# A change to a kernel

A Trainium2 kernel in raw Bass. Each change is traced through the code before it is run; then its result is given, and at the end why.

## The inputs

From the reference program:

~~~python
D_MODEL = 1024
BATCH = 1
SEQ = 256
DEPTH = 1
D_MIX = D_MODEL
MLA_HEADS = 8
MLA_NOPE = 64
MLA_ROPE = 32
MLA_V = 64
MLA_Q_RANK = 384
MLA_KV_RANK = 256
ROPE_BASE = 10000.0
MOBA_HEADS = 8
MOBA_HEAD_DIM = 64
MOBA_BLOCK = 256
MOBA_TOPK = 3
Q_BLOCK = 128
D_FF = 2816
FFN_RES = 0.5
EPS = 1e-6
NEG_INF = -1e30
IN_SPLITS = (MLA_Q_RANK, MLA_KV_RANK, MLA_ROPE,
             MOBA_HEADS * MOBA_HEAD_DIM, MOBA_HEADS * MOBA_HEAD_DIM, MOBA_HEADS * MOBA_HEAD_DIM)
D_IN = sum(IN_SPLITS)
D_CAT = MLA_HEADS * MLA_V + MOBA_HEADS * MOBA_HEAD_DIM
DEPTH_2 = 2
CHUNK = 64
N_MIXERS = 4
NORM_EPS = 1e-6
PLE_DIM = 256
SSD_D_INNER = 2 * D_MODEL
SSD_HEAD_DIM = 64
SSD_HEADS = SSD_D_INNER // SSD_HEAD_DIM
SSD_GROUPS = 4
SSD_HEADS_PER_GROUP = SSD_HEADS // SSD_GROUPS
SSD_STATE = 128
SSD_CONV = 4
SSD_CONV_DIM = SSD_D_INNER + 2 * SSD_GROUPS * SSD_STATE
SSD_IN_DIM = SSD_D_INNER + SSD_CONV_DIM + SSD_HEADS
RET_HEADS = 4
RET_QK_DIM = D_MODEL // RET_HEADS
DIFF_HEADS = 8
def setup_inputs(seed=0):
    out = dict(first_inputs(seed))
    for name, value in second_inputs(seed + 1).items():
        if name != "x":
            out[name + "_2"] = value
    return out
def setup_inputs(seed=0):
    import zlib
    import numpy as np
    out = dict(_drawn_inputs(seed))
    spreads = {}
    factors = {'ffn1_norm': 4.05,
     'mix_norm': 4.4,
     'mla_q_norm': 8.0,
     'mla_kv_norm': 8.0,
     'ffn2_norm': 5.013,
     'ffn_norm_2': 5.385,
     'ple_norm_2': 5.606,
     'ret_norm_2': 3.23}
    for name, (base, spread) in spreads.items():
        noise = np.random.default_rng([zlib.crc32(name.encode()), seed]).standard_normal(out[name].shape)
        drawn = base * np.exp(spread * noise) if base else spread * noise
        out[name] = __import__('jax').numpy.asarray(drawn.astype(out[name].dtype))
    for name, factor in factors.items():
        out[name] = (out[name] * factor).astype(out[name].dtype)
    return out
~~~

## The kernel

This version passes the check below. Parts that the changes do not touch are left out, as marked.

~~~python
from contextlib import ExitStack
import numpy as np
import concourse.bass as bass
from concourse import mybir
ALU = mybir.AluOpType
ACT = mybir.ActivationFunctionType
AX_X = mybir.AxisListType.X
F32 = mybir.dt.float32
F32R = mybir.dt.float32r
I32 = mybir.dt.int32
U32 = mybir.dt.uint32
P = 128
S = 256
NT = S // P
D = 1024
KD = D // P
# ... lines 17 to 19 left out
BANK = 512
FF = 2816
PAIRS = FF // (2 * P)
UNIT = 2048
RING = 4
HIGHS = 3
AHEAD = 2
Q_RANK, KV_RANK, ROPE, HALF = 384, 256, 32, 16
NOPE, VD, HD, HEADS = 64, 64, 64, 8
QK = NOPE + ROPE
LATENT = Q_RANK + KV_RANK + ROPE
# ... lines 31 to 36 stand in the diff
SSD_RING = 4
TURN_BANKS = ((0, 1, 6, 7, 2, 3, 4, 5), (4, 5, 6, 7, 0, 1, 2, 3))
CONV_DIM = DI + 2 * SSD_GROUPS * P
CONV_PAIRS = CONV_DIM // (2 * P)
X_PAIRS = DI // (2 * P)
GROUP = DI // SSD_GROUPS
# ... lines 43 to 45 left out
for head in range(SSD_HEADS):
    if step < SSD_GROUPS * KD and head - 1 not in Z_DONE_AT:
        Z_STEP_OF_HEAD[head] = step
        step += 1
        if step % KD == 0:
            Z_DONE_AT[head] = step // KD - 1
assert step == SSD_GROUPS * KD
# ... lines 53 to 57 left out
ROWS = NT * PEER_HEADS
DIAGS = 4
EARLY_HEADS = 3
EARLY_ROWS = 8
HEAD_AT = {3: 4, 4: 20, 5: 36, 6: 52, 7: 68}
HEAD_SLOTS = KD
PROJ_AT, PROJ_SLOTS = 92, 8
PAIRS_APART = 5
C_ID, C_TRI, C_STRI = 0, 128, 256
# ... lines 67 to 77 left out
(N_FFN1, N_MIX, N_FFN2, N_FINAL1, N_SSD, N_PEER0, N_PLE0, N_RET, N_PEER1, N_PLE1, N_FINAL) = range(11)
T_OF = {n: i for i, n in enumerate((N_FFN1, N_MIX, N_FFN2, N_SSD, N_PEER0, N_PLE0, N_RET, N_PEER1, N_PLE1))}
ROW_OF = {n: i for i, n in enumerate((N_FINAL1, N_PEER0, N_PEER1, N_FINAL))}
(E_FFN1, E_MIX, E_FFN2, E_SSD, E_RET) = range(5)
BUSY_BEFORE = {N_FFN1: 6, N_MIX: 3, N_FFN2: 3, N_SSD: 10, N_PEER0: 0, N_PEER1: 0}
WHOLE_NO = {n: i for i, n in enumerate(BUSY_BEFORE)}
TURN_BANK = 4
TILE_NO = {(n, t): NT * i + t for i, n in enumerate((N_PLE0, N_RET, N_PLE1)) for t in range(NT)}
TILE_BANKS = {N_PLE0: ((0, 1), (2, 3)), N_RET: ((4, 6), (5, 7)), N_PLE1: ((0, 1), (2, 3))}
HALF_KD = KD // 2
# ... lines 88 to 91 left out
U_FFN = 3 * PAIRS
U_MIX = 3 + 4 + 2 + 2 + 1 + 4
# ... lines 94 to 98 left out
A_MIX = A_FFN1 + U_FFN
A_FFN2 = A_MIX + U_MIX
# ... lines 101 to 103 left out
A_RET = A_PLE0 + U_PLE
# ... lines 105 to 138 left out
def build(nc, x, pos_row, pos_col, consts_d, ret_consts_d, vecs_d, gains_d, gain_cols_d, wide_d, units_d, conv_d, pt_d, uv0, uv1, out):
    with ExitStack() as ctx:
# ... lines 141 to 148 left out
        bank = [ctx.enter_context(nc.psum_tensor(f"bank{i}", [P, BANK], F32)) for i in range(8)]
        h = sb("h", [P, NT, D])
        xn = sb("xn", [P, NT, D])
        xT = (sb("xT_hi", [P, KD, S], F32R),
# ... lines 153 to 157 left out
        warm = sb("warm", [P, N_FINAL + 3])
# ... lines 159 to 170 left out
        ident = consts[:, C_ID:C_ID + P]
# ... lines 172 to 202 left out
        qT = arena[:, after_ffn:after_ffn + HEADS * S].rearrange("p (h s) -> p h s", s=S)
        attn = region([at[0]], "attn", NT, D)
        cT = parts(at, "cT", 5, S)
# ... lines 206 to 212 left out
        kT = region(at, "kT", HEADS, S)
# ... lines 214 to 217 left out
        turns = region(at, "turns", NT, HALF)
# ... lines 219 to 315 left out
        lw_loaded = [sem(f"lw_loaded{i}") for i in range(RING)]
        lw_used = sem("lw_used")
# ... lines 318 to 323 left out
        stored = sem("stored")
# ... lines 325 to 334 left out
        first_tile = sem("first_tile")
# ... lines 336 to 353 left out
        cT_done = sem("cT_done")
        cT_act = sem("cT_act")
        cT_dve = sem("cT_dve")
        q_act = sem("q_act")
        kv_act = sem("kv_act")
        q_roped = sem("q_roped")
        k_built = sem("k_built")
        qkT_done = sem("qkT_done")
        qkT_act = sem("qkT_act")
        qkT_dve = sem("qkT_dve")
# ... lines 364 to 370 left out
        attn_ready = sem("attn_ready")
        catT_done = sem("catT_done")
        catT_act = sem("catT_act")
        catT_dve = sem("catT_dve")
# ... lines 375 to 449 left out
        def _(sp):
            def load_unit(u, slot, stored=0):
                sp.dma_start(lw[:, slot, :], units_d[u + stored]).then_inc(lw_loaded[slot], 16)
            for t in range(NT):
                sp.dma_start(h[:, t, :], x[t * P:(t + 1) * P]).then_inc(x_loaded[t], 16)
            for u in range(RING):
                if u == 1:
                    sp.wait_ge(x_loaded[NT - 1], 16)
# ... lines 458 to 471 stand in the diff
                    load_units(A_RET, A_RET + 8, 8)
                    load_units(A_RET + 8, A_RET + 16, -8)
                    loaded = A_RET + 16
                load_units(loaded, first)
                sp.wait_ge(row_landed[SLOTS - 2], 16 * (layer + 1) * (ROWS * TOPK // SLOTS))
                loaded = first
            load_units(loaded, UNITS)
            for t in range(NT):
                sp.wait_ge(normed, 2 * N_FINAL + t + 1)
                sp.dma_start(out[t * P:(t + 1) * P], xn[:, t, :]).then_inc(stored, 16)
            sp.wait_ge(stored, NT * 16)
        @block.gpsimd
        def _(pool):
            def gathers(layer):
# ... lines 486 to 504 left out
                with pool.Fori(0, ROWS // 2 - 1) as i:
# ... lines 506 to 532 left out
        def _(act):
# ... lines 534 to 538 left out
            def copy(o, i):
                return nc.scalar.activation(o, i, ACT.Copy)
            units_split = [0]
            def high_part(u, i=0):
                no = SPLIT_NO[u]
                act.wait_ge(lw_loaded[u % RING], i * (12 // RING * 16) + 16 * (u // RING + 1))
                if no >= HIGHS:
                    act.wait_ge(lw_used, i * 12 + (SPLIT_UNITS[no - HIGHS] + 1))
                if u == A_FFN1 and i == 0:
                    half = UNIT // 2
                    copy(w_hi[:, 0, 0:half], lw[:, 0, 0:half]).then_inc(first_hi, 1)
                    copy(w_hi[:, 0, half:], lw[:, 0, half:]).then_inc(hi_ready, 1)
                    return
                copy(w_hi[:, no % HIGHS, :], lw[:, u % RING, :]).then_inc(hi_ready, 1)
            def split(last):
                for u in range(units_split[0], min(last, UNITS)):
                    if u not in WHOLE:
                        high_part(u)
                units_split[0] = max(units_split[0], min(last, UNITS))
            def multiplied(n, ahead=AHEAD):
                split(n + ahead)
                act.wait_ge(lw_used, n)
# ... lines 561 to 564 left out
            def norm(n, ahead=0):
# ... lines 566 to 579 left out
                if n in T_OF:
                    for b in range(4):
                        act.wait_ge(turned, 4 * WHOLE_NO[n] + b + 1)
                        for e in range(2):
                            k = 2 * b + e
                            ins = nc.scalar.activation(xT[0][:, k, :], bank[TURN_BANK + b][:, e * S:(e + 1) * S], ACT.Identity,
                                                       scale=gain_col[:, T_OF[n], k:k + 1])
                        ins.then_inc(xT_act, 1)
            def sigmoid_table(i):
                nc.scalar.activation(warm[:, i:i + 1], ident[:, 0:1], ACT.Sigmoid)
# ... lines 590 to 594 left out
            def high_tile(n, t, ks=range(KD)):
                for k in ks:
                    half, at = k // HALF_KD, k % HALF_KD
                    if at == 0:
                        act.wait_ge(tile_turned, 2 * TILE_NO[n, t] + half + 1)
                    ins = nc.scalar.activation(xT[0][:, k, t * P:(t + 1) * P], bank[TILE_BANKS[n][t][half]][:, at * P:(at + 1) * P],
# ... lines 601 to 603 left out
            def ffn(f):
                first = (A_FFN1, A_FFN2)[f]
                def silu(j, i=0):
                    act.wait_ge(lw_used, i * 12 + (first + (3 * j + 1 if j else 2)))
# ... lines 608 to 622 left out
            def angles():
                act.wait_ge(ang_ready, 1)
                nc.scalar.activation(sin[:, :, :], ang[:, :, :], ACT.Sin)
                nc.scalar.activation(cos[:, :, :], ang[:, :, :], ACT.Sin, scale=0.5).then_inc(sin_ready, 1)
            def attention():
# ... lines 628 to 637 stand in the diff
                    for t in range(NT):
                        if c or t:
# ... lines 640 to 653 stand in the diff
                        copy(q[:, t, 4 * c:4 * c + 4, :], bank[(5, 6, 7, 2)[2 * t + c]][:, 0:4 * QK].rearrange("p (h c) -> p h c", c=QK)).then_inc(q_act, 1)
                multiplied(A_MIX + 12)
                for t in range(NT):
                    for c in range(2):
# ... lines 658 to 667 stand in the diff
                        act.wait_ge(pT_done, g - SOFT_RING + 1)
                    slot = g % SOFT_RING
                    nc.scalar.activation(prob[:, slot, 0:P], sbias[:, slot, 0:P], ACT.Exp, bias=nmax[:, slot, 0:1],
                                         accum_out=psum_of[:, 0, g:g + 1])
                    nc.scalar.activation(prob[:, slot, P:], sbias[:, slot, P:], ACT.Exp, bias=nmax[:, slot, 1:2],
                                         accum_out=psum_of[:, 1, g:g + 1]).then_inc(p_ready, 1)
                def probT_copy(g):
# ... lines 675 to 677 left out
                    copy(probT[:, g % SOFT_RING, :], bank[2 + g % 2][:, 0:TRI]).then_inc(pT_ready, 1)
                split(A_MIX + 15)
                for g in range(2 * HEADS + 1):
                    if g < 2 * HEADS:
                        exps_of(g)
                    if g >= 1:
# ... lines 684 to 690 stand in the diff
                nc.scalar.activation(grt[:, :, g:g + 1], gms[:, :, g:g + 1], ACT.Sqrt).then_inc(grp_root, 1)
            def group_turn(m):
                dst = (yT, roT)[m]
                for i in range(8):
                    act.wait_ge(yT_done, 8 * m + i + 1)
                    copy(dst[0][:, 2 * i:2 * i + 2, :], bank[TURN_BANKS[m][i]][:, :].rearrange("p (k s) -> p k s", s=S)).then_inc(yT_act, 1)
# ... lines 697 to 699 left out
            def ssd():
                act.wait_ge(vecs_loaded, 16)
                nc.scalar.activation(ssd_a[:, :], vecs[:, V_ALOG:V_ALOG + SSD_HEADS], ACT.Exp)
                multiplied(A_SSD + 2)
                copy(dt_turned[0:SSD_HEADS, :], bank[6][0:SSD_HEADS, 0:S]).then_inc(dt_moved, 1)
                act.wait_ge(dt_abs, 1)
                nc.scalar.activation(dts[:, 2], dts[:, 1], ACT.Exp, scale=-1.0).then_inc(dt_exp, 1)
                act.wait_ge(dt_one, 1)
                nc.scalar.activation(dts[:, 4], dts[:, 3], ACT.Ln).then_inc(dt_log, 1)
                def first_tap(i):
                    multiplied(A_SSD + 1 + i + 1)
# ... lines 711 to 718 left out
                def conv_silu(i):
                    act.wait_ge(conv_done, i + 1)
                    if i < X_PAIRS:
                        if i >= 2:
                            act.wait_ge(xs_done, i - 1)
                        dst = conv_out[:, i % 2]
                    else:
                        dst = bc[:, 2 * (i - X_PAIRS):2 * (i - X_PAIRS) + 2, :]
                    nc.scalar.activation(dst, conv_acc[:, i % 2], ACT.Silu).then_inc(conv_act, 1)
                def xs_copy(i):
                    act.wait_ge(xs_done, i + 1)
                    copy(xs[:, :, 2 * P * i:2 * P * (i + 1)], bank[4 + i % 2][:, :].rearrange("p (t n) -> p t n", t=NT)).then_inc(xs_ready, 1)
# ... lines 731 to 739 left out
                nc.scalar.activation(from_start, dts[:, 8, 1], ACT.Exp, scale=-1.0).then_inc(decays_ready, 1)
                for g in range(SSD_GROUPS):
                    act.wait_ge(cb_done, g + 1)
                    copy(cb[:, g, :], bank[2 + g][:, 0:TRI]).then_inc(cb_ready, 1)
# ... lines 744 to 750 left out
                def gate(c):
                    act.wait_ge(lw_used, A_SSD + 1 + CONV_PAIRS + 2 * (c + 1))
                    for t in range(NT):
                        copy(z[:, t, c * BANK:(c + 1) * BANK], bank[6 + t][:, :]).then_inc(z_ready, 1)
# ... lines 755 to 786 left out
            def retention():
                for c in range(4):
                    multiplied(A_RET + 2 * (c + 1))
                    copy(rv[:, 0, c * BANK:(c + 1) * BANK], bank[4 + 2 * (c % 2)][:, :]).then_inc(rv_act, 1)
# ... lines 791 to 796 left out
                def silu(i):
                    for t in range(NT):
                        nc.scalar.activation(rgate[:, t, i * BANK:(i + 1) * BANK], bank[2 * (i % 2) + t][:, :], ACT.Silu).then_inc(rg_ready, 1)
# ... lines 800 to 810 left out
                act.wait_ge(lw_used, A_RET + 24)
                silu(RET_HEADS - 1)
                group_turn(1)
            def peer_keys(layer):
                first = (A_PEER0, A_PEER1)[layer]
                act.wait_ge(lw_loaded[first % RING], 16 * (first // RING + 1))
                act.wait_ge(lw_used, first)
                copy(wide[:, :], lw[:, first % RING, :]).then_inc(lw_used, 1)
                act.dma_start(pt_whole, pt_d[:, layer]).then_inc(pt_loaded, 16)
            def peer(layer):
                first = (A_PEER0, A_PEER1)[layer]
                def queries(i):
# ... lines 823 to 825 left out
                    copy(pqT[:, i % 2], bank[4 + i % 2][:, :].rearrange("p (k s) -> p k s", s=S)).then_inc(pq_act, 1)
                def scores(i):
                    act.wait_ge(score_done, 8 * layer + i + 1)
                    src = bank[6 + i % 2][:, :].rearrange("p (t k) -> p t k", t=NT)
                    for t in ((slice(0, NT),) if i < 7 else (slice(0, 1), slice(1, 2))):
                        dst = score[:, 0:ROWS, :].rearrange("p (t r) k -> p t r k", t=NT)[:, t, i, :]
                        copy(dst, src[:, t, :]).then_inc(score_act, 1)
# ... lines 833 to 842 left out
                def beside(slot):
# ... lines 844 to 850 left out
                    if slot == PROJ_AT - 8:
                        split((A_PLE0, A_PLE1)[layer] + 1)
                        act.wait_ge(pt_loaded, 16 * (layer + 1))
                        copy(pT[0], pt_whole).then_inc(pT_high, 1)
# ... lines 855 to 868 left out
            def ple(layer):
                n, first = (N_PLE0, N_PLE1)[layer], (A_PLE0, A_PLE1)[layer] + 1
                def sigmoid(c, t):
                    if t == 0:
                        act.wait_ge(gate_first, 2 * layer + c + 1)
                    else:
                        act.wait_ge(lw_used, first + 2 * (c + 1))
                    nc.scalar.activation(ple_gate[:, t, c * BANK:(c + 1) * BANK], bank[2 * c + t][:, :], ACT.Sigmoid).then_inc(pg_ready, 1)
# ... lines 877 to 935 left out
        def _(dve):
# ... lines 937 to 943 left out
            def first_low(half):
                dve.wait_ge((first_hi, hi_ready)[half], 1)
                part = slice(half * (UNIT // 2), (half + 1) * (UNIT // 2))
                V.tensor_tensor(w_lo[:, 0, part], lw[:, 0, part], w_hi[:, 0, part].bitcast(F32),
                                ALU.subtract).then_inc((first_lo, lo_ready)[half], 1)
# ... lines 949 to 956 left out
            def split(last):
                for u in range(units_split[0], min(last, UNITS)):
                    if u not in WHOLE:
                        low_part(u)
                units_split[0] = max(units_split[0], min(last, UNITS))
            def multiplied(n):
                split(n + AHEAD)
                dve.wait_ge(lw_used, n)
            def low_of(parts, ks, src):
                return V.tensor_tensor(parts[1][:, ks, :], src.rearrange("p (k s) -> p k s", s=S), parts[0][:, ks, :].bitcast(F32),
                                       ALU.subtract)
            def norm(n, ahead=0):
                for t in range(NT):
# ... lines 970 to 973 left out
                    else:
                        dst = h if n == N_FINAL1 else xn
# ... lines 976 to 1004 left out
            def low_tile(n, t, ks=range(KD)):
                for k in ks:
                    half, at = k // HALF_KD, k % HALF_KD
                    if at == 0:
                        dve.wait_ge(tile_act, 2 * TILE_NO[n, t] + half + 1)
# ... lines 1010 to 1017 left out
            def add_to_h(sources, scale=None, last=True):
                for i, (b, t, c) in enumerate(sources):
                    part = h[:, t, c:c + BANK]
                    if scale is None:
                        ins = V.tensor_tensor(part, bank[b][:, :], part, ALU.add)
                    else:
                        ins = V.scalar_tensor_tensor(part, bank[b][:, :], scale, part, ALU.mult, ALU.add)
                    if last and (i + 1 == len(sources) or sources[i + 1][1] != t):
                        ins.then_inc(h_ready, 1)
            def add_last(end, n, sources, scale=None):
                split(n + 1)
                dve.wait_ge(first_tile, end + 1)
                add_to_h([x for x in sources if x[1] == 0], scale)
                multiplied(n)
                add_to_h([x for x in sources if x[1] == 1], scale)
            def ffn(f):
# ... lines 1034 to 1059 left out
                add_last((E_FFN1, E_FFN2)[f], first + U_FFN, [(4 + 2 * t + c, t, c * BANK) for t in range(NT) for c in range(2)], 0.5)
            def positions():
# ... lines 1062 to 1076 left out
                link(V.tensor_scalar(turns[:, :, :], ang[:, :, :], float(1 / (2 * np.pi)), 12582912.0, ALU.mult, ALU.add))
                link(V.tensor_scalar(turns[:, :, :], turns[:, :, :], -12582912.0, None, ALU.add))
                parts = (6.25, 0.03125, 31.0 / 16384.0)
                for part in parts + (float(2 * np.pi - sum(parts)),):
                    link(V.scalar_tensor_tensor(ang[:, :, :], turns[:, :, :], -part, ang[:, :, :], ALU.mult, ALU.add))
# ... lines 1082 to 1095 left out
                V.tensor_tensor(tmp[2], x1, s, ALU.mult)
                link(V.tensor_tensor(tmp[3], x2, c, ALU.mult))
                V.tensor_tensor(x1, tmp[0], tmp[1], ALU.subtract)
                return V.tensor_tensor(x2, tmp[2], tmp[3], ALU.add)
            def attention():
# ... lines 1101 to 1112 stand in the diff
                for t in range(NT):
# ... lines 1114 to 1123 stand in the diff
                    V.tensor_copy(kf[:, t, :, NOPE:], u1[:, t, kr:].unsqueeze(1).to_broadcast([P, HEADS, ROPE])).then_inc(k_built, 1)
                split(A_MIX + 12)
# ... lines 1126 to 1135 stand in the diff
                    link(V.reciprocal(rsum[:, :, heads], psum_of[:, :, heads]))
                    dve.wait_ge(pv_done, (m + 1) * HEADS)
                    for t in range(NT):
                        V.tensor_tensor(attn[:, t, m * MOBA:(m + 1) * MOBA].rearrange("p (h c) -> p h c", c=VD),
                                        bank[4 + 2 * m + t][:, :].rearrange("p (h c) -> p h c", c=VD),
                                        rsum[:, t, heads].unsqueeze(2).to_broadcast([P, HEADS, VD]),
# ... lines 1142 to 1150 stand in the diff
                    dve.wait_ge(s_done, g + 1)
                    if g >= SOFT_RING:
                        dve.wait_ge(p_ready, g - SOFT_RING + 1)
                    scale = float(np.float32(QK ** -0.5)) if g < HEADS else HD ** -0.5
                    slot = g % SOFT_RING
                    V.scalar_tensor_tensor(sbias[:, slot, :], bank[g % 2][:, 0:TRI], scale, bias, ALU.mult, ALU.add).then_inc(s_read, 1)
                    dve.wait_ge(s_read, g + 1)
                    V.tensor_reduce(nmax[:, slot, 0:1], sbias[:, slot, 0:P], AX_X, ALU.max, negate=True)
# ... lines 1159 to 1172 stand in the diff
            def group_norm(m, g, src, gate):
                dve.wait_ge(grp_root, 4 * m + g + 1)
                link(V.reciprocal(grs[:, :, g:g + 1], grt[:, :, g:g + 1]))
                if g == 0:
                    dve.wait_ge(wide_loaded, 16 * (m + 1))
                for t in range(NT):
                    part = src[:, t, g * GROUP:(g + 1) * GROUP]
# ... lines 1180 to 1184 left out
            def group_out(m, src, gate=None):
                dst = (yT, roT)[m]
                def low(g):
                    for i in (2 * g, 2 * g + 1):
                        dve.wait_ge(yT_act, 8 * m + i + 1)
                        low_of(dst, slice(2 * i, 2 * i + 2), bank[TURN_BANKS[m][i]][:, :]).then_inc(yT_dve, 1)
                for g in range(4):
                    if gate is not None:
                        dve.wait_ge(rg_ready, NT * (g + 1))
                    group_norm(m, g, src, gate)
# ... lines 1195 to 1201 left out
                multiplied((A_PEER0, A_PEER1)[m] - 4)
                add_to_h([(TURN_BANKS[m][t], t, 0) for t in range(NT)], last=False)
                add_last((E_SSD, E_RET)[m], (A_PEER0, A_PEER1)[m], [(TURN_BANKS[m][2 + t], t, BANK) for t in range(NT)])
            def ssd():
# ... lines 1206 to 1222 left out
                def cums():
# ... lines 1224 to 1226 left out
                    both, low = slice(0, 2 * SSD_HEADS), slice(SSD_HEADS, 2 * SSD_HEADS)
# ... lines 1228 to 1296 left out
            def retention():
                for c in range(4):
                    multiplied(A_RET + 2 * (c + 1))
                    V.tensor_copy(rv[:, 1, c * BANK:(c + 1) * BANK], bank[5 + 2 * (c % 2)][:, :]).then_inc(rv_dve, 1)
                dve.wait_ge(ret_loaded, 16)
                for i in range(8):
                    multiplied(A_RET + 8 + i + 1)
                    src = bank[i % 4][:, :].rearrange("p (e s) -> p e s", s=S)
# ... lines 1305 to 1307 left out
                    dst = (rqT, rkT)[i // 4]
                    V.tensor_tensor(dst[:, 2 * (i % 4), :], by_cos[:, 0, :], by_sin[:, 1, :], ALU.subtract)
                    V.tensor_tensor(dst[:, 2 * (i % 4) + 1, :], by_sin[:, 0, :], by_cos[:, 1, :], ALU.add).then_inc(rotated, 1)
# ... lines 1311 to 1328 left out
            def peer(layer):
# ... lines 1330 to 1336 left out
                def sums(of, n):
                    half = n // EARLY_ROWS
# ... lines 1339 to 1537 left out
            V.memset(warm[:, :], 1.0).then_inc(warm_set, 1)
            norm(N_FFN1, A_FFN1 + 1)
            ffn(0)
            norm(N_MIX)
            attention()
            norm(N_FFN2)
# ... lines 1544 to 1547 left out
            norm(N_PEER0)
# ... lines 1549 to 1551 left out
            norm(N_PEER1)
# ... lines 1553 to 1555 left out
        def _(pe):
# ... lines 1557 to 1559 left out
            arriving = [None]
            def next_unit(u=None, i=0):
                if u is None:
                    while unit[0] in WHOLE:
                        unit[0] += 1
                    u = unit[0]
                    unit[0] += 1
                no = SPLIT_NO[u]
                if u == A_FFN1 and i == 0:
                    pe.wait_ge(first_lo, 1)
                else:
                    pe.wait_ge(lo_ready, i * 12 + (no + 1))
                return w_hi[:, no % HIGHS, :], w_lo[:, u % RING, :]
            def product(o, lhsT, rhs, start, stop, **more):
                mm(o, lhsT[0], rhs[0], start, False, **more)
                mm(o, lhsT[0], rhs[1], False, False, **more)
                return mm(o, lhsT[1], rhs[0], False, stop, **more)
            def arrived(k):
                if arriving[0] and k % 2 == 0:
                    pe.wait_ge(arriving[0][0], arriving[0][1] + k // 2 + 1)
            def both(parts, *at):
                return [a[at] for a in parts]
            def stay_busy(b, products):
                for _ in range(products):
                    mm(bank[b][:, 0:S], zeros, consts[:, 0:S], True, True)
            def norm(n):
                stay_busy(2 if n in (N_PEER0, N_PEER1) else 0, BUSY_BEFORE[n])
                for t in range(NT):
                    if t == 1 and n == N_FFN1:
                        stay_busy(0, 2)
                    pe.wait_ge(normed, 2 * n + t + 1)
                    for b in range(4):
                        for k in range(2):
                            ins = nc.tensor.transpose(bank[TURN_BANK + b][:, k * S + t * P:k * S + (t + 1) * P],
                                                      xn[:, t, (2 * b + k) * P:(2 * b + k + 1) * P], ident)
                        if t == 1:
                            ins.then_inc(turned, 1)
                arriving[0] = (xT_dve, 4 * WHOLE_NO[n])
            def turn_tile(n, t):
                pe.wait_ge(normed, NT * n + t + 1)
                for half in range(2):
                    for at in range(HALF_KD):
                        k = half * HALF_KD + at
                        ins = nc.tensor.transpose(bank[TILE_BANKS[n][t][half]][:, at * P:(at + 1) * P], xn[:, t, k * P:(k + 1) * P], ident)
                    ins.then_inc(tile_turned, 1)
            ALL = slice(None)
# ... lines 1606 to 1608 left out
            def turned_steps(outs, src, u=None, i=0, units_left=None):
                w = [a.rearrange("p (k n) -> p k n", k=KD) for a in next_unit(u, i)]
                for e in range(2):
                    if e == 1 and units_left is not None:
                        pe.wait_ge(lw_used, units_left)
                    for k in range(KD):
                        if e == 0:
                            arrived(k)
                        ins = product(outs[e], both(w, ALL, k, slice(e * P, (e + 1) * P)), both(src, ALL, k, ALL), k == 0, k == KD - 1)
                        if (e, k) == (1, KD - 1):
                            arriving[0] = None
                            ins.then_inc(lw_used, 1)
# ... lines 1621 to 1623 left out
            def rows(*layer):
                for _ in row_steps(*layer):
                    pass
            def row_steps(outs, src, kts, width, by_tile=False):
                K, at_k = sum(kts), 0
                for n in kts:
                    w = [a[:, 0:n * width].rearrange("p (k n) -> p k n", n=width) for a in next_unit()]
                    if by_tile and at_k + n == K:
                        for o, t, a, b in outs:
                            for k in range(n):
                                if t == 0:
                                    arrived(at_k + k)
                                ins = product(o, both(src, ALL, at_k + k, slice(t * P, (t + 1) * P)), both(w, ALL, k, slice(a, b)),
                                              at_k + k == 0, at_k + k == K - 1)
                            ins.then_inc((first_tile, lw_used)[t], 1)
                        yield
                        break
                    for k in range(n):
# ... lines 1642 to 1645 left out
                        if k == n - 1:
                            ins.then_inc(lw_used, 1)
# ... lines 1648 to 1650 left out
            def rows_by_tile(n, outs, first_done, turn_at=None):
                w = []
                for t in range(NT):
                    for k in range(KD):
                        half, at = k // HALF_KD, k % HALF_KD
                        if (t, k) == (0, turn_at):
                            turn_tile(n, 1)
                        if at == 0:
                            pe.wait_ge(tile_dve, 2 * TILE_NO[n, t] + half + 1)
                            if t == 0:
                                w.append([a.rearrange("p (k n) -> p k n", n=BANK) for a in next_unit()])
                        ins = product(outs[t], both(xT, ALL, k, slice(t * P, (t + 1) * P)), both(w[half], ALL, at, ALL), k == 0, k == KD - 1)
                        if t == 0 and k == KD - 1 and first_done:
                            ins.then_inc(first_done, 1)
                        if t == 1 and at == HALF_KD - 1:
                            ins.then_inc(lw_used, 1)
            def ffn(f):
                first = (A_FFN1, A_FFN2)[f]
                def gate_up(u, j, i=0):
                    for g in range(2):
                        w = [a.rearrange("p (k n) -> p k n", k=KD) for a in next_unit(u + g, i)]
                        for ft in range(2):
                            for k in range(KD):
                                if ft == 0:
                                    arrived(k)
                                if (u, j, g, ft, k) == (A_FFN1, 0, 0, 0, KD // 2):
                                    pe.wait_ge(lo_ready, 1)
                                ins = product(bank[2 * (j % 2) + ft][:, g * S:(g + 1) * S], both(w, ALL, k, slice(ft * P, (ft + 1) * P)),
                                              both(xT, ALL, k, ALL), k == 0, k == KD - 1)
                        arriving[0] = None
                        ins.then_inc(lw_used, 1)
                def down(u, j, i=0):
                    w = [a.rearrange("p (e n) -> p e n", e=2) for a in next_unit(u, i)]
                    pe.wait_ge(hT_ready, i * 4 + (PAIRS * f + j + 1))
                    for t, ft in ([(t, ft) for ft in range(2) for t in range(NT)] if j < PAIRS - 1 else
                                  [(t, ft) for t in range(NT) for ft in range(2)]):
                        for c in range(2):
                            ins = product(bank[4 + 2 * t + c][:, :], both(hT, ALL, j % 2, ft, slice(t * P, (t + 1) * P)),
                                          both(w, ALL, ft, slice(c * BANK, (c + 1) * BANK)), j == 0 and ft == 0, True, skip_group_check=True)
                        if j == PAIRS - 1 and (t, ft) == (0, 1):
                            ins.then_inc(first_tile, 1)
                    ins.then_inc(lw_used, 1)
# ... lines 1693 to 1700 left out
            def attention():
                half = LATENT // 2
                rows([(bank[2 * t + c][:, 0:half], t, c * half, (c + 1) * half) for t in range(NT) for c in range(2)],
                     xT, (3, 3, 2), LATENT)
                for i in range(4):
# ... lines 1706 to 1712 stand in the diff
                    for k in range(n):
                        for t in range(NT):
# ... lines 1715 to 1720 stand in the diff
                rows([(bank[(5, 6, 7, 2)[2 * t + c]][:, 0:4 * QK], t, c * 4 * QK, (c + 1) * 4 * QK) for t in range(NT) for c in range(2)],
                     both(cT, ALL, slice(0, 3)), (2, 1), HEADS * QK)
                pe.wait_ge(mv_act, 2)
# ... lines 1724 to 1739 stand in the diff
                    a, b = 64 * (g % 2), 64 * (g % 2) + 64
                    return mqkT[a:b, (g - HEADS) // 2], mqkT[a:b, 4 + (g - HEADS) // 2]
                def scores(g):
                    if g >= 2:
                        pe.wait_ge(s_read, g - 1)
# ... lines 1745 to 1747 left out
                def turn(g):
# ... lines 1749 to 1751 left out
                    for b in range(3):
                        ins = nc.tensor.transpose(bank[2 + g % 2][:, b * P:(b + 1) * P], prob[:, g % SOFT_RING, b * P:(b + 1) * P], ident)
                    ins.then_inc(pT_done, 1)
                def values(g):
                    pe.wait_ge(pT_ready, g + 1)
                    m, e = g // HEADS, g % HEADS
                    v = [(vv[:, t, e, :], mv[:, t, e * HD:(e + 1) * HD])[m] for t in range(NT)]
                    o = [bank[4 + 2 * m + t][:, e * VD:(e + 1) * VD] for t in range(NT)]
# ... lines 1760 to 1782 stand in the diff
                    if m == 1:
                        pe.wait_ge(ro_ready, NT * RET_HEADS)
                        pe.wait_ge(rg_ready, NT * (g + 1))
                    for i in (2 * g, 2 * g + 1):
                        for k in range(2):
                            for t in range(NT):
                                ins = nc.tensor.transpose(bank[TURN_BANKS[m][i]][:, k * S + t * P:k * S + (t + 1) * P], src[:, t, (2 * i + k) * P:(2 * i + k + 1) * P], ident)
                        ins.then_inc(yT_done, 1)
                if m == 0:
                    pe.wait_ge(e_ready, SSD_HEADS)
                    stay_busy(0, 8)
# ... lines 1794 to 1796 left out
                arriving[0] = (yT_dve, 8 * m)
                for c in range(2):
                    steps = row_steps([(bank[TURN_BANKS[m][2 * c + t]][:, :], t, 0, BANK) for t in range(NT)], srcT, (4, 4, 4, 4), BANK, c == 1)
# ... lines 1800 to 1806 left out
            def ssd():
                def steps():
                    w = [a[:, 0:KD * SSD_HEADS].rearrange("p (k n) -> p k n", k=KD) for a in next_unit()]
                    for k in range(KD):
                        ins = product(bank[6][0:SSD_HEADS, 0:S], both(w, ALL, k, ALL), both(xT, ALL, k, ALL), k == 0, k == KD - 1)
                    ins.then_inc(lw_used, 1)
                    pe.wait_ge(dt_moved, 1)
                    for t in range(NT):
                        ins = nc.tensor.transpose(bank[7][:, t * SSD_HEADS:(t + 1) * SSD_HEADS], dt_turned[0:SSD_HEADS, t * P:(t + 1) * P],
                                                  ident[0:SSD_HEADS, 0:SSD_HEADS])
                    ins.then_inc(dt_back, 1)
                def cums():
# ... lines 1819 to 1823 left out
                    for t in range(NT):
                        for copy in range(2):
                            ins = mm(bank[7][copy * SSD_HEADS:(copy + 1) * SSD_HEADS, (t + 1) * P:(t + 2) * P], a[:, t, :], tri, True, True)
# ... lines 1827 to 1948 left out
            def peer(layer):
# ... lines 1950 to 1961 left out
                def projection():
# ... lines 1963 to 1965 left out
                    for c in range(2):
                        for t in range(NT):
                            for k in range(2):
                                ins = product(bank[4 + 2 * c + t][:, :], both(pT, ALL, k, slice(t * P, (t + 1) * P)),
                                              both(w, ALL, k, slice(c * BANK, (c + 1) * BANK)), k == 0, k == 1)
                                if (c, t, k) == (1, 1, 1):
                                    ins.then_inc(lw_used, 1)
# ... lines 1973 to 2101 left out
~~~

## The check

Each version is built for the chip and then run in the instruction-level simulator with its race detector on. The run must end, and the outputs must be finite and agree with the reference within bounds. A version can fail by a data race, a semaphore race, a deadlock, NaN or inf, wrong values, a read of memory that it has not written, or a refusal by the build. The simulator fills memory that was never written with NaN and refuses most reads of bytes that still belong to an earlier tile.

## Change 1, to the kernel above

~~~diff
--- before.py
+++ after.py
@@ -31,6 +31,8 @@
 MOBA = HEADS * HD
 SOFT_RING = 3
 TRI = 3 * P
+QK_BANKS = (5, 6, 7, 2, 0, 1, 3, 4)
+QK_OF_ACT = (4, 5)
 DI = 2048
 SSD_HEADS, SSD_GROUPS, SSD_P = 32, 4, 64
 HEADS_OF_GROUP = SSD_HEADS // SSD_GROUPS
@@ -458,14 +460,18 @@
                 load_unit(u, u)
             def load_units(first, end, stored=0):
                 turns = (end - first) // RING
-                with sp.Fori(0, turns) as i:
-                    for u in range(first, first + RING):
-                        sp.wait_ge(lw_used, RING * i + (u - RING + 1))
-                        load_unit(RING * i + u, u % RING, stored)
+                if turns:
+                    with sp.Fori(0, turns) as i:
+                        for u in range(first, first + RING):
+                            sp.wait_ge(lw_used, RING * i + (u - RING + 1))
+                            load_unit(RING * i + u, u % RING, stored)
                 for u in range(first + turns * RING, end):
                     sp.wait_ge(lw_used, u - RING + 1)
                     load_unit(u, u % RING, stored)
-            loaded = RING
+            load_units(RING, A_FFN2 - 3)
+            load_units(A_FFN2 - 3, A_FFN2 - 2, 1)
+            load_units(A_FFN2 - 2, A_FFN2 - 1, -1)
+            loaded = A_FFN2 - 1
             for layer, first in enumerate((A_PLE0 + 1, A_PLE1 + 1)):
                 if layer == 1:
                     load_units(loaded, A_RET)
@@ -628,10 +634,10 @@
                 multiplied(A_MIX + 3)
                 copy(u1[:, 0, 0:LATENT // 2], bank[0][:, 0:LATENT // 2])
                 copy(u1[:, 0, LATENT // 2:], bank[1][:, 0:LATENT // 2]).then_inc(latent_act, 1)
-                for i in range(0, 4, 2):
+                def mqk_copy(i):
                     multiplied(A_MIX + 3 + i + 1)
                     copy(mqkT[:, 2 * i:2 * i + 2, :], bank[4 + i][:, :].rearrange("p (k s) -> p k s", s=S)).then_inc(mqk_act, 1)
-                split(A_MIX + 9)
+                mqk_copy(0)
                 act.wait_ge(latent_act, 1)
                 act.wait_ge(latent_dve, 1)
                 for c, (a, b) in enumerate(((0, Q_RANK), (Q_RANK, Q_RANK + KV_RANK))):
@@ -640,14 +646,17 @@
                             act.wait_ge(lat_squared, 2 * c + t)
                         nc.scalar.activation(xn[:, 0, 0:b - a], u1[:, t, a:b], ACT.Square,
                                              accum_out=lss[:, c, t:t + 1]).then_inc(lat_squared, 1)
+                split(A_MIX + 7)
                 act.wait_ge(lat_mean, 1)
                 nc.scalar.activation(lrt[:, :, :], lms[:, :, :], ACT.Sqrt).then_inc(lat_root, 1)
+                mqk_copy(2)
+                split(A_MIX + 9)
+                for i, n in enumerate((2, 2, 1)):
+                    act.wait_ge(cT_done, i + 1)
+                    copy(cT[0][:, 2 * i:2 * i + n, :], bank[2 + i][:, 0:n * S].rearrange("p (k s) -> p k s", s=S)).then_inc(cT_act, 1)
                 multiplied(A_MIX + 9)
                 for t in range(NT):
                     copy(mv[:, t, :], bank[t][:, :]).then_inc(mv_act, 1)
-                for i, n in enumerate((2, 2, 1)):
-                    act.wait_ge(cT_done, i + 1)
-                    copy(cT[0][:, 2 * i:2 * i + n, :], bank[2 + i][:, 0:n * S].rearrange("p (k s) -> p k s", s=S)).then_inc(cT_act, 1)
                 multiplied(A_MIX + 11)
                 for t in range(NT):
                     for c in range(2):
@@ -658,10 +667,11 @@
                         src = bank[(0, 1, 3, 4)[2 * t + c]][:, :].rearrange("p (h c) -> p h c", c=NOPE + VD)
                         copy(kf[:, t, 4 * c:4 * c + 4, 0:NOPE], src[:, :, 0:NOPE]).then_inc(kv_act, 1)
                         copy(vv[:, t, 4 * c:4 * c + 4, :], src[:, :, NOPE:]).then_inc(kv_act, 1)
-                for i in range(0, 8, 2):
+                nc.scalar.activation(warm[:, N_MIX:N_MIX + 1], ident[:, 0:1], ACT.Exp)
+                for i in QK_OF_ACT:
                     act.wait_ge(qkT_done, i + 1)
                     dst = (qT, kT)[i // 4]
-                    copy(dst[0:QK, 2 * (i % 4):2 * (i % 4) + 2, :], bank[i][0:QK, :].rearrange("p (h s) -> p h s", s=S)).then_inc(qkT_act, 1)
+                    copy(dst[0:QK, 2 * (i % 4):2 * (i % 4) + 2, :], bank[QK_BANKS[i]][0:QK, :].rearrange("p (h s) -> p h s", s=S)).then_inc(qkT_act, 1)
                 def exps_of(g):
                     act.wait_ge(max_ready, g + 1)
                     if g >= SOFT_RING:
@@ -684,7 +694,7 @@
                         probT_copy(g - 1)
                 for b in range(4):
                     act.wait_ge(catT_done, b + 1)
-                    copy(xT[0][:, 2 * b:2 * b + 2, :], bank[b][:, :].rearrange("p (k s) -> p k s", s=S)).then_inc(catT_act, 1)
+                    copy(xT[0][:, 2 * b:2 * b + 2, :], bank[4 + b][:, :].rearrange("p (k s) -> p k s", s=S)).then_inc(catT_act, 1)
                 split(A_FFN2 + AHEAD)
             def group_root(m, g):
                 act.wait_ge(grp_mean, 4 * m + g + 1)
@@ -1101,12 +1111,14 @@
                 multiplied(A_MIX + 3)
                 V.tensor_copy(u1[:, 1, 0:LATENT // 2], bank[2][:, 0:LATENT // 2])
                 V.tensor_copy(u1[:, 1, LATENT // 2:], bank[3][:, 0:LATENT // 2]).then_inc(latent_dve, 1)
-                for i in range(1, 4, 2):
+                def mqk_copy(i):
                     multiplied(A_MIX + 3 + i + 1)
                     V.tensor_copy(mqkT[:, 2 * i:2 * i + 2, :], bank[4 + i][:, :].rearrange("p (k s) -> p k s", s=S)).then_inc(mqk_dve, 1)
+                split(A_MIX + 6)
                 dve.wait_ge(lat_squared, 4)
                 V.tensor_scalar(lms[:, 0, :], lss[:, 0, :], 1.0 / Q_RANK, EPS, ALU.mult, ALU.add)
                 V.tensor_scalar(lms[:, 1, :], lss[:, 1, :], 1.0 / KV_RANK, EPS, ALU.mult, ALU.add).then_inc(lat_mean, 1)
+                mqk_copy(1)
                 dve.wait_ge(lat_root, 1)
                 link(V.reciprocal(lrs[:, :, :], lrt[:, :, :]))
                 dve.wait_ge(vecs_loaded, 16)
@@ -1114,10 +1126,11 @@
                     V.scalar_tensor_tensor(cn[:, t, 0:Q_RANK], u1[:, t, 0:Q_RANK], lrs[:, 0, t:t + 1], vecs[:, V_QN:V_QN + Q_RANK], ALU.mult, ALU.mult)
                     V.scalar_tensor_tensor(cn[:, t, Q_RANK:], u1[:, t, Q_RANK:Q_RANK + KV_RANK], lrs[:, 1, t:t + 1],
                                            vecs[:, V_KVN:V_KVN + KV_RANK], ALU.mult, ALU.mult).then_inc(lat_normed, 1)
-                split(A_MIX + 11)
+                mqk_copy(3)
                 for i, n in enumerate((2, 2, 1)):
                     dve.wait_ge(cT_act, i + 1)
                     low_of(cT, slice(2 * i, 2 * i + n), bank[2 + i][:, 0:n * S]).then_inc(cT_dve, 1)
+                split(A_MIX + 11)
                 kr = Q_RANK + KV_RANK
                 link(rope(u1[:, :, kr:kr + HALF], u1[:, :, kr + HALF:], [P, NT, HALF]))
                 for t in range(NT):
@@ -1126,10 +1139,12 @@
                 dve.wait_ge(q_act, 4)
                 rope(q[:, :, :, NOPE:NOPE + HALF], q[:, :, :, NOPE + HALF:], [P, NT, HEADS, HALF]).then_inc(q_roped, 1)
                 split(A_MIX + 14)
-                for i in range(1, 8, 2):
-                    dve.wait_ge(qkT_done, i + 1)
-                    dst = (qT, kT)[i // 4]
-                    V.tensor_copy(dst[0:QK, 2 * (i % 4):2 * (i % 4) + 2, :], bank[i][0:QK, :].rearrange("p (h s) -> p h s", s=S)).then_inc(qkT_dve, 1)
+                for i in range(8):
+                    if i not in QK_OF_ACT:
+                        dve.wait_ge(qkT_done, i + 1)
+                        dst = (qT, kT)[i // 4]
+                        V.tensor_copy(dst[0:QK, 2 * (i % 4):2 * (i % 4) + 2, :],
+                                      bank[QK_BANKS[i]][0:QK, :].rearrange("p (h s) -> p h s", s=S)).then_inc(qkT_dve, 1)
                 def normalise(m):
                     heads = slice(m * HEADS, (m + 1) * HEADS)
                     dve.wait_ge(p_ready, (m + 1) * HEADS)
@@ -1142,9 +1157,6 @@
                                         ALU.mult).then_inc(attn_ready, 1)
                 for g in range(2 * HEADS):
                     bias = mask
-                    if g == 0:
-                        dve.wait_ge(qkT_act, 4)
-                        dve.wait_ge(qkT_dve, 4)
                     if g >= HEADS:
                         bias = nbias[:, g % SOFT_RING, :]
                         link(V.scalar_tensor_tensor(bias, dist[:, :], -(2.0 ** -(g - HEADS + 1)), mask, ALU.mult, ALU.add))
@@ -1159,14 +1171,18 @@
                     V.tensor_reduce(nmax[:, slot, 1:2], sbias[:, slot, P:], AX_X, ALU.max, negate=True).then_inc(max_ready, 1)
                     if g == HEADS + 4:
                         normalise(0)
+                def cat_low(b):
+                    dve.wait_ge(catT_act, b + 1)
+                    low_of(xT, slice(2 * b, 2 * b + 2), bank[4 + b][:, :]).then_inc(catT_dve, 1)
+                for b in range(2):
+                    cat_low(b)
                 normalise(1)
-                for b in range(4):
-                    dve.wait_ge(catT_act, b + 1)
-                    low_of(xT, slice(2 * b, 2 * b + 2), bank[b][:, :]).then_inc(catT_dve, 1)
                 split(A_MIX + 15)
-                multiplied(A_FFN2 - 2)
-                add_to_h([(4 + t, t, 0) for t in range(NT)], last=False)
-                add_last(E_MIX, A_FFN2, [(6 + t, t, BANK) for t in range(NT)])
+                for b in range(2, 4):
+                    cat_low(b)
+                multiplied(A_FFN2 - 1)
+                add_to_h([(t, t, 0) for t in range(NT)], last=False)
+                add_last(E_MIX, A_FFN2, [(2 + t, t, BANK) for t in range(NT)])
             def group_mean(m, g):
                 dve.wait_ge(grp_squared, 8 * m + 2 * (g + 1))
                 V.tensor_scalar(gms[:, :, g:g + 1], gss[:, :, g:g + 1], 1.0 / GROUP, EPS, ALU.mult, ALU.add).then_inc(grp_mean, 1)
@@ -1706,7 +1722,6 @@
                     turned_pair(halves(bank[4 + i]), xT)
                 pe.wait_ge(latent_act, 1)
                 pe.wait_ge(latent_dve, 1)
-                rows([(bank[t][:, :], t, 0, BANK) for t in range(NT)], xT, (4, 4), BANK)
                 pe.wait_ge(lat_normed, 2)
                 pe.wait_ge(mqk_act, 1)
                 for i, n in enumerate((2, 2, 1)):
@@ -1715,6 +1730,7 @@
                             ins = nc.tensor.transpose(bank[2 + i][:, k * S + t * P:k * S + (t + 1) * P],
                                                       cn[:, t, (2 * i + k) * P:(2 * i + k + 1) * P], ident)
                     ins.then_inc(cT_done, 1)
+                rows([(bank[t][:, :], t, 0, BANK) for t in range(NT)], xT, (4, 4), BANK)
                 pe.wait_ge(cT_dve, 3)
                 pe.wait_ge(mqk_act, 2)
                 pe.wait_ge(mqk_dve, 2)
@@ -1724,16 +1740,18 @@
                 rows([(bank[(0, 1, 3, 4)[2 * t + c]][:, :], t, c * BANK, (c + 1) * BANK) for t in range(NT) for c in range(2)],
                      both(cT, ALL, slice(3, 5)), (2,), D)
                 pe.wait_ge(q_roped, 1)
-                pe.wait_ge(kv_act, 8)
-                pe.wait_ge(k_built, 2)
                 for m, src in enumerate((q, kf)):
+                    if m == 1:
+                        pe.wait_ge(kv_act, 8)
+                        pe.wait_ge(k_built, 2)
                     for i in range(4):
                         for e in range(2):
                             for t in range(NT):
-                                ins = nc.tensor.transpose(bank[4 * m + i][0:QK, e * S + t * P:e * S + (t + 1) * P], src[:, t, 2 * i + e, :], ident)
+                                ins = nc.tensor.transpose(bank[QK_BANKS[4 * m + i]][0:QK, e * S + t * P:e * S + (t + 1) * P],
+                                                          src[:, t, 2 * i + e, :], ident)
                         ins.then_inc(qkT_done, 1)
-                pe.wait_ge(qkT_act, 4)
-                pe.wait_ge(qkT_dve, 4)
+                pe.wait_ge(qkT_act, 2)
+                pe.wait_ge(qkT_dve, 2)
                 def operands(g):
                     if g < HEADS:
                         return qT[0:QK, g], kT[0:QK, g]
@@ -1760,23 +1778,43 @@
                     mm(o[0], probT[:, g % SOFT_RING, 0:P], v[0], True, True)
                     mm(o[1], probT[:, g % SOFT_RING, P:2 * P], v[0], True, False)
                     mm(o[1], probT[:, g % SOFT_RING, 2 * P:], v[1], False, True).then_inc(pv_done, 1)
+                def cat_turn(b):
+                    for k in range(2):
+                        for t in range(NT):
+                            ins = nc.tensor.transpose(bank[4 + b][:, k * S + t * P:k * S + (t + 1) * P],
+                                                      attn[:, t, (2 * b + k) * P:(2 * b + k + 1) * P], ident)
+                    ins.then_inc(catT_done, 1)
                 for g in range(2 * HEADS + 3):
                     if g < 2 * HEADS:
                         scores(g)
+                    if g == 2:
+                        pe.wait_ge(qkT_dve, 6)
                     if 2 <= g < 2 * HEADS + 2:
                         turn(g - 2)
                     if g >= 3:
                         values(g - 3)
-                for b in range(4):
-                    if b % 2 == 0:
-                        pe.wait_ge(attn_ready, b + 2)
-                    for k in range(2):
-                        for t in range(NT):
-                            ins = nc.tensor.transpose(bank[b][:, k * S + t * P:k * S + (t + 1) * P], attn[:, t, (2 * b + k) * P:(2 * b + k + 1) * P], ident)
-                    ins.then_inc(catT_done, 1)
-                arriving[0] = (catT_dve, 0)
-                for c in range(2):
-                    rows([(bank[4 + 2 * c + t][:, :], t, 0, BANK) for t in range(NT)], xT, (4, 4), BANK, c == 1)
+                    if g == 2 * HEADS + 1:
+                        pe.wait_ge(attn_ready, NT)
+                        for b in range(2):
+                            cat_turn(b)
+                def out_unit(c, half, by_tile=False):
+                    w = [a.rearrange("p (k n) -> p k n", n=BANK) for a in next_unit()]
+                    for t, k in ([(t, k) for t in range(NT) for k in range(4)] if by_tile else
+                                 [(t, k) for k in range(4) for t in range(NT)]):
+                        kk = 4 * half + k
+                        if c == 0 and t == 0 and k % 2 == 0:
+                            pe.wait_ge(catT_dve, kk // 2 + 1)
+                        ins = product(bank[2 * c + t][:, :], both(xT, ALL, kk, slice(t * P, (t + 1) * P)), both(w, ALL, k, ALL), kk == 0, kk == KD - 1)
+                        if by_tile and (t, k) == (0, 3):
+                            ins.then_inc(first_tile, 1)
+                    ins.then_inc(lw_used, 1)
+                out_unit(0, 0)
+                pe.wait_ge(attn_ready, 2 * NT)
+                for b in range(2, 4):
+                    cat_turn(b)
+                out_unit(1, 0)
+                out_unit(0, 1)
+                out_unit(1, 1, True)
             def group_out(m, src, srcT):
                 def turn(g):
                     pe.wait_ge(grp_ready, 8 * m + 2 * (g + 1))
~~~

### Trace

1. The diff, in order.
   - Constants: `QK_BANKS`, `QK_OF_ACT`.
   - SP: a guard on zero turns; units A_FFN2-3 and A_FFN2-2 come from each other's rows of `units_d`.
   - ACT: `mqk_copy(0)`, `split(A_MIX + 7)` and `mqk_copy(2)` are spread around the latent norm; cT copies precede mv copies; an Exp writes a `warm` column; ACT now copies qkT parts 4 and 5; catT is read from banks 4 to 7.
   - DVE: same reordering; six qkT parts; the g == 0 waits go; two `cat_low` precede `normalise(1)`; output adds read banks 0 to 3.
   - PE: cn transposes precede the mv product; qkT transposes use `QK_BANKS`, with later kv waits; catT uses banks 4 to 7; `out_unit` writes banks 0 to 3.

2. Unit order. Let M = A_MIX; U_MIX is 16, so A_FFN2 = M+16. The output units are M+12 to M+15, stored as (c0,h0), (c0,h1), (c1,h0), (c1,h1). `load_units(A_FFN2 - 3, A_FFN2 - 2, 1)` puts row M+14 in M+13's slot, and the next call puts row M+13 in M+14's slot. PE consumes (0,0), (1,0), (0,1), (1,1), which matches. The slot waits are still lw_used u-3, and loading resumes at M+15.

3. Does the latent part deadlock?
   - ACT's `mqk_copy(0)` splits through M+5 and waits for lw_used M+4. The squares follow, then `split(M+7)` makes high M+6, needing lw_used M+4.
   - DVE makes low M+5 in `split(A_MIX + 6)`, sees lat_squared 4, raises lat_mean, and `mqk_copy(1)` needs high M+6, which ACT makes before waiting on lat_mean.
   - ACT's `mqk_copy(2)` needs lw_used M+6, so low M+5, already made. DVE's `mqk_copy(3)` needs highs M+7 and M+8 (the latter at lw_used M+6) and lw_used M+7, so low M+6.
   - No cycle appears.

4. cT, mv, q, kv. PE transposes cn into banks 2, 3, 4 after latent_dve 1 (banks 2 and 3 read) and mqk_act 1 (bank 4 read). The mv product uses banks 0 and 1, released by latent_act 1. DVE's `split(M+11)` needs high M+10, which needs lw_used M+8, one mv unit; lows M+7 and M+8 are already made. q goes to banks 5, 6, 7, 2 after cT_dve 3, mqk_act 2 and mqk_dve 2. kv goes to 0, 1, 3, 4 after mv_act 2. Every reader is covered.

5. qkT. q transposes reuse banks 5, 6, 7, 2 after q_roped 1, which follows q_act 4. kf transposes use 0, 1, 3, 4 after kv_act 8 and k_built 2. DVE increments qkT_dve for parts 0, 1, 2, 3, 6, 7 (six); ACT increments qkT_act for 4 and 5 (two). Are the first scores early? They need qT heads 0 to 2 (parts 0, 1) and kT heads 0 to 2 (parts 4, 5); PE waits for qkT_dve 2 and qkT_act 2. Banks 0 and 1 were read by ACT. At g = 2, `pe.wait_ge(qkT_dve, 6)` precedes `turn(0)` into bank 2, and head 4 and bank 4 are reached later. The removed DVE waits are replaced by s_done, raised after PE passed its own.

6. The Exp into `warm[:, N_MIX:N_MIX + 1]`. Column 1 lies inside N_FINAL + 3 columns, and `ident` also feeds `sigmoid_table`. Any earlier ACT write to that column in its norm would precede `act.wait_ge(latent_act, 1)`, a wait on ACT's own later increment. The bodies of the norm are left out, but an ordering exists either way.

7. catT. At g = 17 PE waits attn_ready 2, so `normalise(0)` has read banks 4 and 5, then transposes into them. `values(15)` at g = 18 writes banks 6 and 7. DVE's `cat_low(0)` and `cat_low(1)` do not block PE's pv_done 16. Later attn_ready 4 releases banks 6 and 7 for `cat_turn(2)` and `cat_turn(3)`. xT was last read by the mv product, far earlier on the PE queue.

8. Output products. `out_unit(0, 0)` writes banks 0 and 1 after catT_dve 1; DVE raises that after reading score 15, so both banks are free. `out_unit(1, 0)` writes 2 and 3, released by pT_ready 16 in `values(15)`. Low M+14 comes from `split(A_MIX + 15)`; high M+15 needs lw_used M+13; low M+15 comes from `multiplied(A_FFN2 - 1)`. Progress holds. The third unit completes banks 0 and 1 with lw_used M+15, which is DVE's wait; the fourth raises first_tile with bank 2 complete. h_ready counts stay the same.

9. Who writes banks 0 to 3 next? After attention the next whole norm is N_FFN2. PE's `norm` begins with `stay_busy(2 if n in (N_PEER0, N_PEER1) else 0, BUSY_BEFORE[n])`; for N_FFN2 this is `stay_busy(0, 3)`. It issues three `mm(bank[b][:, 0:S], zeros, consts[:, 0:S], True, True)` before any `pe.wait_ge(normed, ...)`. Formerly bank 0 held catT, whose last reader was covered by catT_dve. Now bank 0 holds output tile 0, columns 0 to 511.

10. Is DVE's read of bank 0 finished by then? DVE reads it in `add_to_h([(t, t, 0) for t in range(NT)], last=False)`, after lw_used M+15. That call raises no semaphore because of `last=False`. PE's last waits are lo_ready for M+15, raised in the split before that add, and catT_dve 4, earlier still. In `out_unit(1, 1, True)` c is 1, so it has no catT wait. PE can finish its 24 matmuls and write zeros into bank 0 with nothing ordering this after the DVE add. The Trainium skill says TensorE writing and VectorE reading one bank and quadrant at once collide, with no arbitration.

11. Could a later line close it? normed for N_FFN2 does depend on h_ready, but its wait stands after `stay_busy`. The PE main sequence is left out, but `BUSY_BEFORE` lists N_FFN2 with 3 and DVE runs `norm(N_FFN2)` directly after `attention()`. The norm's own turns use banks 4 to 7, whose catT readers are covered by catT_dve 4. Bank 0 alone is exposed.

12. Weighing. Slots, units, qkT banks and counters close. The unordered pair is the filler matmul into bank 0 against the DVE add of output tile 0. If timing keeps the add ahead the values may survive, but the missing order holds on every schedule, so the race detector should report it. The forecast is a data race on PSUM bank 0.

Verdict before the run: it fails with a data race (chance of passing: 5 in 100).

### Result

The version failed with a data race.

~~~text
PsumBankConflict: PSUM bank conflict (core 0): PE WRITE(bank0) and the earlier DVE READ(bank0) both use PSUM bank 0, partitions 0-31, and nothing orders them: the earlier instruction is DVE instruction #246 and engine PE is only synchronized with DVE instructions through #244.
Prior Instruction I-4083 : DVE TensorTensor wait:S[lw_used]>=48 out=[dt.float32@h_set:[[2048, 128], [1, 512]]] in=[dt.float32@bank0_set:[[512, 128], [1, 512]], dt.float32@h_set:[[2048, 128], [1, 512]]] op=AluOpType.add 
Current Instruction I-10496 :  PE Matmult out=[dt.float32@bank0_set:[[512, 128], [1, 256]]] in=[dt.float32@consts_set:[[1185, 128], [1, 256]], dt.float32@consts_set+896:[[1185, 128], [1, 128]]] start_tensor_calc=True stop_tensor_calc=True tile_size=(128, 128) tile_position=(0, 0) 
~~~

## Trying a fix

Steps 9 and 10 found it. Current I-10496 is the `zeros` filler of `stay_busy(0, 3)`; prior I-4083, DVE #246, is the bank 0 add after lw_used 48, while PE knows DVE only through #244. The filler needs a bank whose readers catT_dve 4 covers: bank 4.

~~~diff
--- before.py
+++ after.py
@@ -1600,5 +1600,5 @@
                     mm(bank[b][:, 0:S], zeros, consts[:, 0:S], True, True)
             def norm(n):
-                stay_busy(2 if n in (N_PEER0, N_PEER1) else 0, BUSY_BEFORE[n])
+                stay_busy(TURN_BANK if n == N_FFN2 else 2 if n in (N_PEER0, N_PEER1) else 0, BUSY_BEFORE[n])
                 for t in range(NT):
                     if t == 1 and n == N_FFN1:
~~~

PE waits for catT_dve 4 inside `out_unit(0, 1)`, so both reads of bank 4 precede the filler, and the later transposes into that bank follow in queue order. Banks 0 to 3 are next written after both normed waits, hence after the adds. No count or space changes. The remaining risk is a second fault in left-out lines that the first one hid, which looks small. Chance of passing: 90 in 100.

The patched version passed the check.

The pass confirms that the filler into bank 0 was the fault, and no second one showed in the simulator; the patched version was not run on a chip. The patch cures the fault: the filler now writes bank 4, whose readers PE has already waited for. It gives up nothing of the change, adds no wait and keeps the three filler products ahead of the `normed` waits. No other printed filler needs the same mend.

## Why change 1 failed

The deciding rule is the Trainium skill's PSUM page: a TensorE write and a VectorE read of one bank and quadrant at once collide, with no arbitration. The missing order matters without an overlap too: a filler that finishes before the add has overwritten columns 0 to 255 of the output tile that the add still has to read. On hardware an overlap raises an error notification and the reader mostly gets wrong data; how often the two would overlap was not measured.

The trace in hindsight. The forecast was right, and by the real cause. Steps 9 and 10 decided it, and both hold: the filler precedes every `normed` wait of its norm, and the `last=False` add raises no semaphore. Step 6 rested on a left-out norm body and step 11 on a left-out PE main sequence; the message bears out step 11, since PE writes bank 0 from `consts` after the add. The patched version keeps the swapped unit rows, the `QK_BANKS` layout and the reordered waits, so its pass agrees with steps 2 to 8 in the simulator, though no run tested those parts one by one.

To carry over. When a change moves results to other PSUM banks, check the next write to each of those banks, filler matmuls with a fixed bank number included. If another engine reads the result, the write needs a chain of waits that orders it after the last read; the increment waited for may be the reader's own or any that is ordered after that read.
